# A change to a kernel

A Trainium2 kernel in raw Bass. Each change is traced through the code before it is run; then its result is given, and at the end why.

## The inputs

From the reference program:

~~~python
D_MODEL = 1024
BATCH = 1
SEQ = 256
DEPTH = 2
N_A_LAYERS = max(1, DEPTH // 2)
N_B_LAYERS = DEPTH - N_A_LAYERS
D_RNN = 1536
N_RNN_BLOCKS = 16
RNN_BLOCK = D_RNN // N_RNN_BLOCKS
CONV_WIDTH = 4
RGLRU_C = 8.0
D_FF = -(-8 * D_MODEL // (3 * 256)) * 256
N_HEADS = 16
N_KV_GROUPS = 4
HEADS_PER_GROUP = N_HEADS // N_KV_GROUPS
D_QK = 96
D_V = 64
ROPE_DIMS = D_QK // 4
ROPE_THETA = 500000.0
CMP_BLOCK = 32
CMP_STRIDE = 16
CMP_HIDDEN = 256
SEL_BLOCK = 64
SEL_TOPK = 8
WINDOW = 512
Q_BLOCK = 128
N_BRANCH = 3
EPS = 1e-6
DEPTH_2 = 1
CHUNK = 64
N_PREV_CHUNKS = 8
BAND = (N_PREV_CHUNKS + 1) * CHUNK
HEAD_DIM = 64
H_A = 8
H_B = 4
V_DIM_B = 2 * HEAD_DIM
W_A = H_A * HEAD_DIM
QK_B = H_B * 2 * HEAD_DIM
W_B = H_B * V_DIM_B
REL_CLIP = 128
N_REL = 2 * REL_CLIP + 1
ROT_DIM = HEAD_DIM // 4
D_FF_2 = 4 * D_MODEL
LN_EPS = 1e-5
RMS_EPS = 1e-5
NEG_INF = -1e30
DEEPNORM_ALPHA = (2.0 * DEPTH_2) ** 0.25
DEEPNORM_BETA = (8.0 * DEPTH_2) ** -0.25
N_GATES = 2
def setup_inputs(seed=0):
    out = dict(first_inputs(seed))
    for name, value in second_inputs(seed + 1).items():
        if name != "x":
            out[name + "_2"] = value
    return out
def setup_inputs(seed=0):
    import zlib
    import numpy as np
    out = dict(_drawn_inputs(seed))
    spreads = {}
    factors = {'norm_g': 3.971,
     'a_conv_b': 3.758,
     'a_b_ra': 8.0,
     'a_b_ix': 8.0,
     'kv_norm_g': 8.0,
     'cmp_pos_k': 8.0,
     'cmp_pos_v': 12.178,
     'b_gate_bias': 52.41,
     'b_gate_2': 6.33,
     'rel_bias_2': 2.995,
     'lambda_q1_2': 8.0,
     'lambda_k1_2': 8.0,
     'lambda_q2_2': 46.568,
     'lambda_k2_2': 36.936,
     'subln_g_2': 5.672,
     'ln1_b_2': 2.708,
     'ln2_b_2': 2.798}
    for name, (base, spread) in spreads.items():
        noise = np.random.default_rng([zlib.crc32(name.encode()), seed]).standard_normal(out[name].shape)
        drawn = base * np.exp(spread * noise) if base else spread * noise
        out[name] = __import__('jax').numpy.asarray(drawn.astype(out[name].dtype))
    for name, factor in factors.items():
        out[name] = (out[name] * factor).astype(out[name].dtype)
    return out
~~~

## The kernel

This version passes the check below. Parts that the changes do not touch are left out, as marked.

~~~python
from contextlib import ExitStack
import numpy as np
import concourse.bass as bass
from concourse import mybir
from concourse.alu_op_type import AluOpType as ALU
ACT = mybir.ActivationFunctionType
AX_X = mybir.AxisListType.X
F32 = mybir.dt.float32
F32R = mybir.dt.float32r
BF16 = mybir.dt.bfloat16
I32 = mybir.dt.int32
P = 128
S = 256
# ... lines 14 to 64 left out
SIGNALS = (
    "rounded", "low_done", "unit_used", "gates_zeroed",
    "half_set", "consts_cast", "added", "squared", "stat_done", "rstd_done", "zn_act", "zn_dve",
# ... lines 68 to 83 left out
def build(nc, a, out):
    with ExitStack() as top:
# ... lines 86 to 89 left out
        sig = {name: semaphore(name) for name in SIGNALS}
# ... lines 91 to 109 left out
        work = sb("work", [P, 4, 512], F32)
# ... lines 111 to 113 left out
        causal_b = sb("causal_b", [P, P], BF16)
        chunk_b = sb("chunk_b", [P, P], BF16)
        ident_b = sb("ident_b", [P, P], BF16)
# ... lines 117 to 122 left out
        banks = [top.enter_context(nc.psum_tensor(f"bank{i}", [P, 512], F32)) for i in range(8)]
# ... lines 124 to 280 left out
        BANK_ORDER = (4, 5, 6, 7, 0, 1, 2, 3)
# ... lines 282 to 288 left out
        def rnn_bank(x_):
            return BANK_ORDER[(x_ + 1) % 8]
# ... lines 291 to 300 left out
        for i in range(NS1 + 4):
            r = REST_AT.get(i, 0)
# ... lines 303 to 306 left out
            if i >= 4 and steps[i - 4][2] == 3:
                t, g, _ = steps[i - 4]
# ... lines 309 to 314 left out
        for i in range(-1, NS1):
# ... lines 316 to 318 left out
            r = REST_AT.get(i, -1)
# ... lines 320 to 325 left out
        b7_before = {use: b7_uses[x_ - 1][1] for x_, (use, _) in enumerate(b7_uses) if x_}
# ... lines 327 to 348 left out
            zeroed = 0
            for u, (kind, src) in enumerate(units):
                slot = u % N_RAW
                if u >= N_RAW:
                    sp.wait_ge(sig["low_done"], u - N_RAW + 1)
                if kind == "gates":
                    zeroed += 1
                    sp.wait_ge(sig["gates_zeroed"], zeroed)
                    for dst, piece in gate_pieces(src, raw[slot]):
                        sp.dma_start(dst, piece).then_inc(raw_landed[slot], 16)
                else:
                    p_, k_, n_ = src.shape
                    dst = raw[slot][0:p_, 0:k_ * n_].rearrange("p (k n) -> p k n", n=n_)
                    sp.dma_start(dst, src).then_inc(raw_landed[slot], 16)
            for t in range(NT):
                for n in range(2):
                    sp.wait_ge(sig["out_ready"], 2 * t + n + 1)
                    sp.dma_start(out[0, P * t:P * (t + 1), 512 * n:512 * n + 512],
                                 xres[:, t, 512 * n:512 * n + 512]).then_inc(s_out, 16)
            sp.wait_ge(s_out, 16 * 2 * NT)
        def gpsimd_program(pool):
            pool.memset(half[:, :], -0.5).then_inc(sig["half_set"], 1)
            def root(i):
                for t in range(NT):
                    if i == 0 and t == 0:
                        pool.wait_ge(sig["half_set"], 1)
                    pool.wait_ge(sig["stat_done"], 2 * i + t + 1)
                    pool.tensor_tensor(rstd[:, t:t + 1], stat[:, 4 + t:5 + t], half[:, 0:1],
                                       ALU.pow).then_inc(sig["rstd_done"], 1)
            root(0)
            pool.memset(xb[:, :, 0:CONV - 1], 0.0).then_inc(sig["zero_pad"], 1)
            for u, (kind, src) in enumerate(units):
                if kind == "gates":
                    pool.wait_ge(sig["low_done"], u - N_RAW + 1)
                    pool.memset(raw[u % N_RAW][:, :], 0.0).then_inc(sig["gates_zeroed"], 1)
            root(1)
            pool.wait_ge(sig["added"], 4)
            pool.dma_start(gb[:, :], a["gate_bias"]).then_inc(s_gb1, 16)
            pool.dma_start(w2k[:, :, :], a["cmp_w2_k"].rearrange("(m p) n -> p m n", p=P)).then_inc(s_w2, 16)
            pool.dma_start(w2v[:, :, :], a["cmp_w2_v"].rearrange("(m p) n -> p m n", p=P)).then_inc(s_w2, 16)
            pool.dma_start(pos_k[:, :], a["pos_k"]).then_inc(s_w2, 16)
            pool.dma_start(pos_v[:, :], a["pos_v"]).then_inc(s_w2, 16)
            root(2)
            pool.wait_ge(sig["keys_act"], 2)
            pool.wait_ge(sig["keys_dve"], 2)
            pool.memset(kv[:, :, 0:2 * 4 * DV], 0.0).then_inc(sig["vc_zero"], 1)
            pc = work_f[:, 1024:2048].rearrange("p (t h c) -> p t h c", t=NT, h=H1)
            pool.wait_ge(sig["bv_split"], 2)
            pool.memset(pc[:, :, :, NC:32], 0.0).then_inc(sig["pc_zero"], 1)
            root(3)
            pool.wait_ge(sig["added"], 12)
            pool.dma_start(bc[:, 0, :], a["final_g"][None, :].to_broadcast([P, D])).then_inc(s_fg, 16)
            pool.dma_start(pos_i[:, :], a["positions"]).then_inc(s_b2, 16)
            for i, nm in enumerate(("lambda_q1_2", "lambda_k1_2", "lambda_q2_2", "lambda_k2_2")):
                pool.dma_start(lamv[:, i, :], a[nm][0:1, :].to_broadcast([P, HD])).then_inc(s_b2, 16)
            pool.dma_start(subg[:, :], a["subln_g_2"][0:1, :].to_broadcast([P, 2 * HD])).then_inc(s_b2, 16)
            pool.dma_start(bias_e[:, :, :], a["rel_rows"]).then_inc(s_b2, 16)
            root(4)
            for t in range(NT):
                pool.wait_ge(sig["ob_var"], t + 1)
                pool.tensor_tensor(sbv[:, t, 1, :], sbv[:, t, 0, :], half[:, 0:HB], ALU.pow).then_inc(sig["ob_rstd"], 1)
            pool.wait_ge(sig["x2_ready"], 1)
            for i, nm in enumerate(("ln1_g_2", "ln1_b_2")):
                pool.dma_start(bc[:, i, :], a[nm][0:1, :].to_broadcast([P, D])).then_inc(s_ln1, 16)
            root(5)
            pool.wait_ge(sig["x3_done"], 2)
            for i, nm in enumerate(("ln2_g_2", "ln2_b_2")):
                pool.dma_start(bc[:, i, :], a[nm][0:1, :].to_broadcast([P, D])).then_inc(s_ln2, 16)
            root(6)
        def tensor_program(pe):
            def mm(out_, lhs, rhs, start, stop):
                return pe.matmul(out_, lhs, rhs, start=start, stop=stop, skip_group_check=True)
            def tr(out_, x, n=P):
                return pe.transpose(out_, x, ident[0:n, 0:n])
            def take(key):
                u = U[key]
                pe.wait_ge(sig["low_done"], u + 1)
                return whi[u % N_SPLIT], wlo[u % N_SPLIT]
            def three(out_, stat_, mov, cols_s, cols_m, start, stop):
                (sh, sl), (mh_, ml_) = stat_, mov
# ... lines 429 to 434 stand in the diff
                    for k in range(nk):
                        last = k == nk - 1
                        if xt is not None:
                            pe.wait_ge(sig["xt_lo"], xt + k + 1)
                        m = three(banks[bank][:, off:off + S], wv, (srch, srcl),
                                  lambda w: w[:, k, P * j:P * (j + 1)], lambda x: x[:, k, :], k == 0, last)
                    xt = None
                return m
            def accumulate(i, hi, lo, lh, ll, c0, first, last):
                wh, wl = (x[:, :].rearrange("p (k n) -> p k n", n=D) for x in (hi, lo))
                for t in range(NT):
                    for ns in (((0,), (1,)) if last else ((0, 1),)):
                        for j in range(2):
                            st, en = first and j == 0, last and j == 1
                            xh, xl = (x[:, c0 + j, P * t:P * (t + 1)] for x in (lh, ll))
                            for n in ns:
                                mm(banks[2 * t + n][:, :], xh, wh[:, j, 512 * n:512 * n + 512], st, False)
                            for n in ns:
                                mm(banks[2 * t + n][:, :], xh, wl[:, j, 512 * n:512 * n + 512], False, False)
                            for n in ns:
                                m = mm(banks[2 * t + n][:, :], xl, wh[:, j, 512 * n:512 * n + 512], False, en)
                        if last and (t, ns) != (1, (1,)):
                            m.then_inc(sig["acc_done"], 1)
# ... lines 458 to 463 stand in the diff
                    if i == 0 and t == 0:
                        pe.wait_ge(s_cst, 16)
                    if i == 7:
                        pe.wait_ge(sig["x3_done"], t + 1)
                    for k in range(KD):
                        if acc is not None and t == 0 and k >= 6:
                            pe.wait_ge(sig["added"], 4 * acc + 2 + k - 6 + 1)
                        m = tr(banks[BANK_ORDER[k]][:, P * t:P * (t + 1)], src[:, t, P * k:P * (k + 1)])
                        if t == NT - 1:
                            m.then_inc(sig["turned"], 1)
            def ffn(f, n, gated, xt):
                nb = n // FB
                g0 = (0, 11, 22)[f]
                for b in range(nb + 1):
                    s = b % 2
                    if b < nb:
                        bg, bu = 4 + 2 * s, 5 + 2 * s
                        hi, lo = take(("gate", f, b))
                        if b >= 2:
                            pe.wait_ge(sig["act_gate"], g0 + b - 1)
                        project_T(hi, lo, bg, xth, xtl, xt=xt if b == 0 else None).then_inc(sig["unit_used"], 1)
                        if gated:
                            hi, lo = take(("up", f, b))
                            if b >= 2:
                                pe.wait_ge(sig["h_made"], g0 + b - 1)
                            project_T(hi, lo, bu, xth, xtl).then_inc(sig["unit_used"], 1)
                    if b:
                        hi, lo = take(("down", f, b - 1))
                        pe.wait_ge(sig["h_split"], g0 + b)
                        accumulate((1, 3, 5)[f], hi, lo, hth[(b - 1) % 2], htl[(b - 1) % 2], 0, b == 1, b == nb)
            to_T(0, zn)
            for x_, (kind, n, j) in enumerate(rnn_uses):
                bank = rnn_bank(x_)
                if kind == "g":
                    if j == 0:
                        hi, lo = take((kind, n))
                        pe.wait_ge(sig["xc_ready"], (3 * n + 2) // 2 + 1)
                    if x_ >= 8:
                        pe.wait_ge(*rnn_freed(x_ - 8))
                    for mtx in range(2):
                        ins = [i for i in range(3) if (i, j) in tiles]
                        for i in ins:
                            col = 896 * mtx + P * tiles[(i, j)]
                            m = three(banks[bank][:, S * mtx:S * (mtx + 1)], (hi, lo), (ch, cl),
                                      lambda w: w[:, col:col + P], lambda x: x[:, 3 * n + i, :],
                                      i == ins[0], i == ins[-1])
                    m.then_inc(sig["unit_used"] if j == 2 else sig["gates_done"], 1)
                    continue
                hi, lo = take((kind, n))
                if x_ == 0:
                    pe.wait_ge(sig["xt_lo"], 2)
                elif x_ >= 8:
                    pe.wait_ge(*rnn_freed(x_ - 8))
                project_T(hi, lo, bank, xth, xtl, xt=0 if x_ == 0 else None).then_inc(sig["unit_used"], 1)
            for u6 in range(6):
                hi, lo = take(("rnn_out", u6))
                if u6 == 0:
                    for b in range(4):
                        pe.wait_ge(*rnn_last[b])
                pe.wait_ge(sig["p_ready"], u6 + 1)
                accumulate(0, hi, lo, ch, cl, 2 * u6, u6 == 0, u6 == 5)
            for b in range(4, 8):
                pe.wait_ge(*rnn_last[b])
            to_T(1, zn, acc=0)
            ffn(0, FF1, True, KD)
            to_T(2, zn, acc=1)
            def project_pieces(s_, key, xh, xl, w, banks_, waits):
                for hf in range(2):
                    hi, lo = take((*key, hf))
                    wh, wl = (x[:, 0:4 * w].rearrange("p (k n) -> p k n", n=w) for x in (hi, lo))
                    for t, bk in enumerate(banks_):
                        o = banks[bk][:, 0:w]
                        if hf == 0:
                            pe.wait_ge(*waits[t])
                        for k in range(4):
                            kk = 4 * hf + k
                            if s_ == 0 and t == 0:
                                pe.wait_ge(sig["xt_lo"], 2 * KD + kk + 1)
                            lhs = [x[:, kk, P * t:P * (t + 1)] for x in (xh, xl)]
                            mm(o, lhs[0], wh[:, k, :], kk == 0, False)
                            mm(o, lhs[0], wl[:, k, :], False, False)
                            m = mm(o, lhs[1], wh[:, k, :], False, kk == KD - 1)
# ... lines 546 to 554 left out
            def kv_slab(s_):
                for _ in project_pieces(s_, ("kv", s_), xth, xtl, min(512, KV - 512 * s_),
                                        (4 + 2 * (s_ % 2), 5 + 2 * (s_ % 2)), slab_waits(s_)):
                    pass
            def keys_T(off, n_out, waits, bks, twice=False):
                for g, bk in zip((0, 2), bks):
# ... lines 561 to 563 left out
                    for j in range(2):
                        for t in range(NT):
# ... lines 566 to 568 left out
                            if twice:
                                m = mm(at(dh), src, ident, True, True)
# ... lines 571 to 583 left out
            def hidden(n):
# ... lines 585 to 594 left out
                for j in range(8):
# ... lines 596 to 601 left out
                    mm(o, bh, wh[0:r_, j, :], st, False)
                    mm(o, bh, wl[0:r_, j, :], False, False)
                    m = mm(o, bl, wh[0:r_, j, :], False, en)
# ... lines 605 to 619 left out
            def heads_T(t, g, bank, signal):
                for j in range(4):
                    h = 4 * g + j
                    m = tr(banks[bank][0:DQK, P * j:P * (j + 1)], q[:, t, DQK * h:DQK * (h + 1)])
# ... lines 624 to 631 left out
            def scores_c(g, slots):
                for t, slot in enumerate(slots):
# ... lines 634 to 636 left out
                    for j in range(4):
                        col = (t * H1 + 4 * g + j) * NC
                        m = mm(banks[sc_bank][:, col:col + NC], qT[slot][:, j, :], kcT[:, NC * g:NC * (g + 1)], True,
# ... lines 640 to 656 left out
            for h_ in range(2):
                m = mm(banks[1][0:DQK, 0:G1 * NC], w2k[:, h_, :], hidT[:, 0, h_, :], h_ == 0, h_ == 1)
# ... lines 659 to 675 left out
            for p4 in range(4):
                ps_ = slice(32 * p4, 32 * p4 + NC)
                for g in range(G1):
                    for h_ in range(2):
                        m = mm(banks[2][ps_, DV * g:DV * (g + 1)], hidT[:, 1, h_, NC * g:NC * (g + 1)], w2v[:, h_, :],
# ... lines 681 to 683 left out
            def rest(r):
# ... lines 685 to 704 left out
                elif r >= 13:
# ... lines 706 to 709 left out
                    for g in (g0, g0 + 1):
                        m = mm(banks[7][:, 256 * (g - g0):256 * (g - g0 + 1)], pcT[:, t, g, :],
                               vcs[g // 2][:, g % 2, :, :].rearrange("p j v -> p (j v)"), True, True)
                    m.then_inc(sig["valued_c"], 1)
            def load_group(k):
                t, g, _ = steps[4 * k]
# ... lines 716 to 721 left out
            def scores(i):
# ... lines 723 to 731 left out
                if i == 0:
                    pe.wait_ge(sig["keys_act"], 4)
                    pe.wait_ge(sig["keys_dve"], 4)
                    pe.wait_ge(sig["consts_cast"], 1)
                o = banks[bk][:, 0:2 * nk].rearrange("p (b s) -> p b s", b=2)
                mm(o, qT[slot][:, j, :], kT[:, g, :, 0:nk], True, False)
                mm(o[:, :, nk - P:nk], ident_b[:, :], causal_b[:, None, :].to_broadcast([P, 2, P]), False,
# ... lines 739 to 752 left out
            def values1(i):
# ... lines 754 to 764 left out
                for b_, off in enumerate((off_vs, off_vw)):
                    o = banks[bk][:, DV * (2 * j + b_):DV * (2 * j + b_ + 1)]
                    for x_ in range(t + 1):
                        m = mm(o, pT[i % NB1][:, P * ((t + 1) * b_ + x_):P * ((t + 1) * b_ + x_ + 1)],
# ... lines 769 to 782 left out
            for t in range(NT):
                pe.wait_ge(sig["o_added"], max(o_at[(t, g)] for g in range(G1)))
                for k in range(KD):
                    if t == 0 and BANK_ORDER[k] in (0, 1):
                        pe.wait_ge(sig["o_added"], len(o_adds))
                    m = tr(banks[BANK_ORDER[k]][:, P * t:P * (t + 1)], o1[:, t, P * k:P * (k + 1)])
# ... lines 789 to 806 left out
            for _ in slab2(7):
# ... lines 808 to 819 left out
            def slabs_b():
                yield from slab2(8)
                for n_, _ in enumerate(slab2(9)):
# ... lines 823 to 825 left out
                for n_, _ in enumerate(slab2(10)):
# ... lines 827 to 829 left out
            def gates_b(c):
                u8, j = c // 2, c % 2
                hi, lo = take(("gates2", u8))
                bank = gate2_bank(c)
# ... lines 834 to 841 left out
                m = project_T(hi, lo, bank, xth, xtl, chunks=(j,), offs=(0,))
                m.then_inc(sig["unit_used"] if j else sig["gate2_done"], 1)
            def scores2(i):
                kind, h, t = steps2[i]
                nk = P * (t + 1)
                if kind == "a":
# ... lines 848 to 854 left out
                    mm(banks[bk][:, 0:nk], qaT[r0:r0 + HD, h // 2, P * t:P * (t + 1)],
# ... lines 856 to 859 left out
                for s2 in range(2):
                    r0 = HD * s2
                    o = banks[s2_banks(i)[s2]][:, 0:nk]
                    mm(o, qbT[r0:r0 + HD, h, P * t:P * (t + 1)], kbT[r0:r0 + HD, h, 0:nk], True, False)
                for s2 in range(2):
                    m = mm(banks[s2_banks(i)[s2]][:, nk - P:nk], ident_b[:, :], chunk_b[:, :], False, True)
# ... lines 866 to 879 left out
            def values2(i):
# ... lines 881 to 891 left out
                for x_ in range(t + 1):
                    m = mm(banks[bk][:, w * h:w * (h + 1)], pT2[i % NB2][:, P * x_:P * (x_ + 1)],
# ... lines 894 to 911 left out
            for t in range(NT):
                for k in range(KD):
                    if t == 0 and k == 0:
                        pe.wait_ge(sig["ob_ready"], 4)
                    if t == 0 and BANK_ORDER[k] in (7, 0, 1):
                        pe.wait_ge(sig["gate2_sig"], {7: 16, 0: 14, 1: 15}[BANK_ORDER[k]])
                    m = tr(banks[BANK_ORDER[k]][:, P * t:P * (t + 1)], ob[:, t, P * k:P * (k + 1)])
                    if t == NT - 1:
                        m.then_inc(sig["turned"], 1)
            for c0 in range(2):
                for x_ in range(2):
                    hi, lo = take(("branch", c0, x_))
                    ks_ = slice(4 * x_, 4 * x_ + 4)
                    for j in range(4):
                        bank = 4 * c0 + j
# ... lines 927 to 931 left out
                        m = project_T(hi, lo, bank, xth[:, ks_, :], xtl[:, ks_, :], 4, 512, (j,), (S * x_,),
# ... lines 933 to 944 left out
        def scalar_program(act):
# ... lines 946 to 974 left out
            def evac_T(i, *dsts):
                for k in range(KD):
                    act.wait_ge(sig["turned"], KD * i + k + 1)
                    for n_, (hi, gain) in enumerate(dsts):
                        ps = banks[BANK_ORDER[k]][:, 0:S]
# ... lines 980 to 1020 left out
            def input_pair(n):
                take_and_finish(("x", n))
                bank = rnn_bank(rnn_place[("x", n, 0)])
                pair = slice(2 * n, 2 * n + 2)
                act.wait_ge(sig["unit_used"], U[("x", n)] + 1)
                act.copy(xb[:, pair, CONV - 1:CONV - 1 + S],
                         banks[bank][:, :].rearrange("p (c s) -> p c s", c=2)).then_inc(sig["xb_made"], 1)
# ... lines 1028 to 1034 left out
            def y_pair(n):
                take_and_finish(("y", n))
                bank = rnn_bank(rnn_place[("y", n, 0)])
                act.wait_ge(sig["unit_used"], U[("y", n)] + 1)
                act.wait_ge(sig["xc_ready"], n + 1)
                fn(yy[:, 2 * n:2 * n + 2, :], banks[bank][:, :].rearrange("p (c s) -> p c s", c=2),
                   ACT.Gelu_apprx_tanh).then_inc(sig["gelu"], 1)
            def gate_group(g):
                take_and_finish(("g", g))
                for j in range(3):
                    c = 3 * g + j
                    bank = rnn_bank(rnn_place[("g", g, j)])
# ... lines 1047 to 1050 left out
                    fn(rr[:, c, :], banks[bank][:, 0:S], ACT.Sigmoid, bias=v_("bra", c)).then_inc(sig["sig_r"], 1)
                    fn(ii[:, c, :], banks[bank][:, S:2 * S], ACT.Sigmoid, bias=v_("bix", c)).then_inc(sig["sig_i"], 1)
# ... lines 1053 to 1158 left out
            def load_c(g, bank, slot):
# ... lines 1160 to 1162 left out
                act.copy(qT[slot][:, :, :],
                         banks[bank][0:DQK, :].rearrange("p (h s) -> p h s", h=4)).then_inc(sig["headsc_act"], 1)
# ... lines 1165 to 1271 left out
            for _ in slab2(7, va, 1.0):
# ... lines 1273 to 1330 left out
            for k in range(KD):
                act.wait_ge(sig["turned"], 6 * KD + k + 1)
                ps = banks[BANK_ORDER[k]][:, 0:S]
# ... lines 1334 to 1347 left out
        def vector_program(dve):
# ... lines 1349 to 1384 left out
            def evac_T(i, *dsts):
                for k in range(KD):
                    dve.wait_ge(sig["xt_hi"], KD * i + k + 1)
                    for hi, lo, gain, signal in dsts:
                        ps, h = banks[BANK_ORDER[k]][:, 0:S], hi[:, k, :].bitcast(F32)
# ... lines 1390 to 1420 left out
            dve.tensor_copy(causal_b[:, :], c_("causal", P))
            dve.tensor_copy(chunk_b[:, :], c_("chunk", P))
            dve.tensor_copy(ident_b[:, :], c_("ident", P)).then_inc(sig["consts_cast"], 1)
# ... lines 1424 to 1539 left out
            def rope(x, n_heads, rot, tc, ts_):
                h2 = rot // 2
                bc_ = lambda tab, lo_, hi_: tab[:, :, None, lo_:hi_].to_broadcast([P, NT, n_heads, hi_ - lo_])
# ... lines 1543 to 1571 left out
            for hf in range(2):
                ls = slice(CS * hf, CS * hf + CS)
                for g in range(G1):
                    m = tt(sum_k[:, g, :, ls], kl[:, g, hf:hf + NC, :],
                           pos_k[:, None, ls].to_broadcast([DQK, NC, CS]), ALU.add)
# ... lines 1577 to 1587 left out
            for odd in range(2):
                ps_ = slice(DV * odd, DV * odd + DV)
                for hf in range(2):
                    ks_ = slice(CS // 2 * hf, CS // 2 * hf + CS // 2)
                    for g in range(G1):
                        m = tt(sum_v[ps_, g, :, ks_], vl[ps_, g, hf:hf + NC, :, odd],
                               pos_v[ps_, None, ks_].to_broadcast([DV, NC, CS // 2]), ALU.add)
# ... lines 1595 to 1620 left out
            def load_c(g, bank, slot):
# ... lines 1622 to 1624 left out
                dve.tensor_copy(qT[slot][:, :, :],
                                banks[bank][0:DQK, :].rearrange("p (h s) -> p h s",
# ... lines 1627 to 1664 left out
            mk = lambda name: c_(name, NT * NC).rearrange("p (t c) -> p t c", t=NT)[:, :, None, :].to_broadcast(
                [P, NT, H1, NC])
            nmax, den, wgt = scl[:, 0], scl[:, 1], scl[:, 2]
            wide = lambda x: x[:, :, :, None].to_broadcast([P, NT, H1, NC])
# ... lines 1669 to 1746 left out
            def values1(i):
# ... lines 1748 to 1759 left out
                k = own.step(tt(src, src, rd1[:, t, hs, :, None].to_broadcast([P, 4, 2, DV]), ALU.mult))
# ... lines 1761 to 1780 left out
            def small():
                dve.wait_ge(s_b2, 16 * 7)
                tt(bias_e[:, :, P:S], bias_e[:, :, P:S], c_("chunk", P)[:, None, :].to_broadcast([P, HA, P]),
# ... lines 1784 to 1853 left out
            for _ in slab2(7, va, 1.0):
# ... lines 1855 to 1868 left out
            def slabs_b():
                yield from slab2(8, qb, RS)
                rotated(8, qb)
                for n_, _ in enumerate(slab2(9, kb, 1.0)):
# ... lines 1873 to 1876 left out
                for n_, _ in enumerate(slab2(10, vb, 1.0)):
# ... lines 1878 to 1906 left out
            def values2(i):
                kind, h, t = steps2[i]
                if kind == "a" and h == HA - 1:
# ... lines 1910 to 1914 left out
                    tt(ob[:, t, 0:WA].rearrange("p (h v) -> p h v", h=HA),
                       banks[bk][:, :].rearrange("p (h v) -> p h v", h=HA),
                       rd2[:, t, 0:HA, None].to_broadcast([P, HA, HD]), ALU.mult).then_inc(sig["ob_ready"], 1)
                if kind == "b" and h == HB - 1:
# ... lines 1919 to 1925 left out
                    k = own.step(tt(o, banks[2 + t][:, :].rearrange("p (h v) -> p h v", h=HB),
                                    sbv[:, t, 1, :, None].to_broadcast([P, HB, 2 * HD]), ALU.mult))
                    dve.wait_ge(own.sem, k)
                    tt(o, o, subg[:, None, :].to_broadcast([P, HB, 2 * HD]), ALU.mult).then_inc(sig["ob_ready"], 1)
# ... lines 1930 to 1943 left out
            for k in range(KD):
                dve.wait_ge(sig["xt_hi"], 6 * KD + k + 1)
                ps = banks[BANK_ORDER[k]][:, 0:S]
# ... lines 1947 to 1951 left out
            for c0 in range(2):
                for x_ in range(2):
                    split_ahead(("branch", c0, x_))
                for j in range(4):
                    c, bank = 4 * c0 + j, 4 * c0 + j
# ... lines 1957 to 1965 left out
                    tt(fa, gT[:, c, :], banks[bank][:, 0:S], ALU.mult)
                    k = own.step(tt(fb, gT[:, KD + c, :], banks[bank][:, S:2 * S], ALU.mult))
# ... lines 1968 to 2058 left out
~~~

## The check

Each version is built for the chip and then run in the instruction-level simulator with its race detector on. The run must end, and the outputs must be finite and agree with the reference within bounds. A version can fail by a data race, a semaphore race, a deadlock, NaN or inf, wrong values, a read of memory that it has not written, or a refusal by the build. The simulator fills memory that was never written with NaN and refuses most reads of bytes that still belong to an earlier tile. The race detector takes semaphore waits and drains, with what follows from them, as order. Queue order serves between TensorE's matmuls and transposes, except in the row-tile case below; on another engine it does not order a compute instruction's write after an earlier compute instruction's read, whatever the distance. It also counts as data races, when nothing orders them, two engines on one PSUM bank and 32-partition quadrant, reads included; two matmuls from different row tiles of one tiling mode into one bank and quadrant; and two Pool instructions in which different Q7 cores both read or both write the same 16 partitions, the cores being counted from each operand's start partition. A wait on an engine's compute instruction covers its earlier compute instructions. Most reads of SBUF or PSUM bytes last written under another tensor's name are refused, padding included.

## Change 1, to the kernel above

~~~diff
--- before.py
+++ after.py
@@ -429,6 +429,10 @@
                 mm(out_, cols_s(sh), cols_m(mh_), start, False)
                 mm(out_, cols_s(sh), cols_m(ml_), False, False)
                 return mm(out_, cols_s(sl), cols_m(mh_), False, stop)
+            def keep_busy(n, bank):
+                for _ in range(n):
+                    mm(banks[bank][:, :].rearrange("p (a s) -> p a s", a=4), ident_b[:, :],
+                       causal_b[:, None, :].to_broadcast([P, 4, P]), True, True)
             def project_T(hi, lo, bank, srch, srcl, nk=KD, wcols=256, chunks=(0, 1), offs=(0, S), xt=None):
                 wv = [x[:, 0:nk * wcols].rearrange("p (k n) -> p k n", n=wcols) for x in (hi, lo)]
                 for j, off in zip(chunks, offs):
@@ -458,6 +462,10 @@
                 m.then_inc(sig["unit_used"], 1)
             def to_T(i, src, acc=None):
                 for t in range(NT):
+                    if i == 1 and t == 0:
+                        pe.wait_ge(sig["consts_cast"], 1)
+                    if i in (1, 2, 4, 5, 7):
+                        keep_busy({7: (11, 18)}.get(i, (3, 9))[t], BANK_ORDER[0] if t == 0 else BANK_ORDER[3])
                     if i in NORM_OF:
                         pe.wait_ge(sig["zn_dve"], 2 * NORM_OF[i] + t + 1)
                         pe.wait_ge(sig["zn_act"], 2 * NORM_OF[i] + t + 1)
~~~

### Trace

1. The diff, hunk by hunk.
 - Hunk 1 adds `keep_busy(n, bank)`: n matmuls into `banks[bank][:, :]`, viewed as [128, 4, 128]. Stationary is `ident_b`, moving is `causal_b` broadcast to [128, 4, 128], and both flags are True. It increments no semaphore.
 - Hunk 2 adds a wait on `consts_cast` at i=1, t=0. It also adds `keep_busy` for i in 1, 2, 4, 5, 7: 3 then 9 matmuls, or 11 then 18 at i=7. The bank is `BANK_ORDER[0]` = 4 at t=0 and `BANK_ORDER[3]` = 7 at t=1. All this stands before the `zn_*` and `x3_done` waits.

2. Are the operands legal? `ident_b` and `causal_b` are bf16 [128, 128] tensors in SBUF. The output is 4 × 128 = 512 fp32 columns, or 2048 bytes, exactly one bank. The Trainium skill's PSUM page allows one bank per matmul. Both operands span 128 partitions, so no second row tile is involved. This closes.

3. Who writes the operands before the first read? DVE runs the casts of `causal_b`, `chunk_b` and `ident_b`, and the last carries `.then_inc(sig["consts_cast"], 1)`. A wait on that instruction covers the earlier ones. `pe.wait_ge(sig["consts_cast"], 1)` at i=1 precedes the first filler, and later calls follow it on the PE queue. Could this wait deadlock? DVE would have to need a PE result later than `to_T(1)` before its casts. They stand at lines 1420–1423, in the setup part, ahead of the layer code shown. No cycle appears in the printed lines.

4. Is bank 4 free at i=1, t=0? Just before `to_T(1, zn, acc=0)` stands `for b in range(4, 8): pe.wait_ge(*rnn_last[b])`. That covers banks 4 through 7, so bank 7 is free of older readers too.

5. i=2, after `ffn(0, FF1, True, KD)`. D_FF is 2816; the `g0` steps of 11 match 11 blocks of 256. Block 9 uses banks 6 and 7, block 10 banks 4 and 5. The last trip, b=11, waits `h_split` ≥ 11, which depends on the hidden values made from banks 4 and 5; `h_split` ≥ 10 covered 6 and 7. The splitting lines are left out, but the dependence is of data. No conflict is shown.

6. i=7 places a filler on bank 4 before `x3_done`. DVE reads banks 4 to 7 in the branch sum: `tt(fa, gT[:, c, :], banks[bank][:, 0:S], ALU.mult)`. Lines 933–944 of the PE program are left out, and they decide whether PE has already waited for those reads. A race here is possible but not shown.

7. Does a filler disturb a result that still lives in a bank? Take i=1. At t=0 the filler writes all of bank 4. Then k=0..7 runs `tr(banks[BANK_ORDER[k]][:, P * t:P * (t + 1)], ...)` and fills columns 0:128 of banks 4, 5, 6, 7, 0, 1, 2, 3. For k=3 the target is bank 7, columns 0:128.

8. At t=1 `keep_busy(9, BANK_ORDER[3])` runs first. Each matmul has start=True and spans `banks[7][:, :]`, columns 0:512. Has the t=0 block been evacuated by then? `turned` is incremented only under `if t == NT - 1`, with NT = 2, so none of this turn's blocks is signalled before t=1. `act.wait_ge(sig["turned"], KD * i + k + 1)` is 12 for i=1, k=3, and arrives only after the t=1 transpose. The block is still needed.

9. The PSUM page says a matmul with the first flag overwrites its output. `ident_b` transposed times `causal_b` gives the causal mask, so columns 0:128 of bank 7 now hold it. The t=1, k=3 transpose restores only columns 128:256. ScalarE then reads `banks[BANK_ORDER[k]][:, 0:S]`, 256 columns: features 384:512 of tokens 0:127 are mask values.

10. Does anything flag this before values differ? Both writes are TensorE full-array instructions; queue order serves between them. The reader waits on `turned`. The memory is written, so no NaN fill is met. Corrupted transposed activations feed `ffn(0)` and later layers. The same overwrite recurs at i=2, 4, 5 and 7, the last directly before the final feed-forward block.

11. Could the result be NaN or inf? The mask constant is filled in lines left out. A magnitude near 1e30 would overflow in the gated product; a moderate one stays finite. The printed lines do not settle it.

12. Ranking: the bank 7 overwrite is certain on every schedule. The i=7 race is only possible. The forecast is finite wrong values, with overflow as the chief alternative.

Verdict before the run: it gives wrong values (chance of passing: 3 in 100).

### Result

The version produced NaN or inf.

~~~text
NonfiniteError: work has 16579 nonfinite elements, 25.29754638671875%
~~~

## Trying a fix

Steps 7 to 9 found the fault: the t=1 filler covers the t=0, k=3 block in bank 7. The message's 16579 nonfinite elements are 25.3% of 65536, and likely are overflowed gated products of mask-fed tokens in `work`, as step 11 feared. Every bank holds a t=0 block, so the repair must spare columns 0:128.

~~~diff
--- before.py
+++ after.py
@@ -430,8 +430,8 @@
                 mm(out_, cols_s(sh), cols_m(ml_), False, False)
                 return mm(out_, cols_s(sl), cols_m(mh_), False, stop)
-            def keep_busy(n, bank):
+            def keep_busy(n, bank, t):
                 for _ in range(n):
-                    mm(banks[bank][:, :].rearrange("p (a s) -> p a s", a=4), ident_b[:, :],
-                       causal_b[:, None, :].to_broadcast([P, 4, P]), True, True)
+                    mm(banks[bank][:, P * t:512].rearrange("p (a s) -> p a s", a=4 - t), ident_b[:, :],
+                       causal_b[:, None, :].to_broadcast([P, 4 - t, P]), True, True)
             def project_T(hi, lo, bank, srch, srcl, nk=KD, wcols=256, chunks=(0, 1), offs=(0, S), xt=None):
                 wv = [x[:, 0:nk * wcols].rearrange("p (k n) -> p k n", n=wcols) for x in (hi, lo)]
@@ -466,5 +466,5 @@
                         pe.wait_ge(sig["consts_cast"], 1)
                     if i in (1, 2, 4, 5, 7):
-                        keep_busy({7: (11, 18)}.get(i, (3, 9))[t], BANK_ORDER[0] if t == 0 else BANK_ORDER[3])
+                        keep_busy({7: (11, 24)}.get(i, (3, 12))[t], BANK_ORDER[0] if t == 0 else BANK_ORDER[3], t)
                     if i in NORM_OF:
                         pe.wait_ge(sig["zn_dve"], 2 * NORM_OF[i] + t + 1)
~~~

At t=1 the filler writes columns 128:512 only. The first flag clears bits, not data, so the t=0 block stays; the t=1 transpose then overwrites 128:256, and the evacuation reads 0:256. Counts of 12 and 24 keep the streamed columns of 9 and 18 wider matmuls. The t=0 transpose already needed bank 7 free. The remaining risk is the bank 4 filler ahead of the `zn` and `x3_done` waits, chiefly at i=7, where left-out waits likely cover it. Chance of passing: 88 in 100.

The patched version passed the check.

The pass confirms that sparing columns 0:128 at t=1 cures the fault, and that the bank 4 filler at i=7 raises no race; the patched version was not run on a chip. No wait is added. The filler stays in place, narrower at t=1, with counts of 12 and 24 keeping the 4608 and 9216 columns of the change. The run does not name the first overflowing instruction; the try's gated product is a guess at left-out lines. The raised counts were not tested alone.

## Why change 1 failed

`to_T` keeps a finished t=0 block in all eight banks until the t=1 half is written, so a TensorE write between the halves has to miss columns 0:128. By the Trainium skill's PSUM page, a `first_mm` matmul clears bits over its bank but overwrites data only where its output lies. Before the change, nothing but the disjoint t=1 transposes ran there. The filler's overwrite would harm a chip too.

The trace in hindsight. Steps 7 to 9 found the real overwrite. Their numbers hold, where the tokens 0:127 of step 9 are to be read as both ends included; as a slice they are 0:128. Step 3 gives lines 1420–1423 for the casts; by the markers they are lines 1421 to 1423, which changes nothing in its argument. The forecast went wrong at steps 11 and 12. Step 11 asked about the mask's magnitude, left it open, and step 12 then chose the finite outcome without a reason.

The printed text leaned the other way. The reference has `NEG_INF = -1e30`, and `mm(o[:, :, nk - P:nk], ident_b[:, :], causal_b[:, None, :]...` accumulates the mask onto scores, so it is additive rather than 0/1. `ffn(0, FF1, True, KD)` is gated: two projections of such data are multiplied, and two factors near 1e30 overflow fp32. The exact fill and the gating lines remain unprinted, so this was a likelihood and not a proof.

Step 6 raised a possible bank 4 race at i=7. The patched version still issues the same 11 full-width matmuls on bank 4 at t=0 before the `x3_done` wait, so the order that keeps them clear of the earlier readers must come from left-out lines. The printed text cannot show which waits give it.

To carry over. When matmuls whose result nobody reads are added, check that their output misses every PSUM result already written and still to be read, such as the first half of a transpose. With the first flag set, check also that no accumulation group is still open in that bank and those quadrants. When their operand is an additive mask, carry its magnitude through the next product or square before choosing between wrong values and inf.
